# Rescheduling of the operand-preparation steps (loads and sums through the `pr` tile) around the first feed-forward product

A Trainium2 kernel in Tile, reviewed for correctness before it was run.

## The reference

~~~python
import math
import jax, jax.numpy as jnp
from jax import lax
import numpy as np
D_MODEL = 1024
BATCH = 1
SEQ = 2048
DEPTH = 1
D_MIX = 2 * D_MODEL
HEAD_DIM = 64
A_WIDTH = D_MIX // 4
A_HEADS = A_WIDTH // HEAD_DIM
B_WIDTH = D_MIX // 4
B_HEADS = B_WIDTH // HEAD_DIM
C_WIDTH = D_MIX // 2
C_HEADS = C_WIDTH // HEAD_DIM
CONV_A_WIDTH = 31
GMLP_CHUNK = 128
SSM_STATE = 128
SSM_GROUPS = 2
SSM_CONV = 4
SSD_CHUNK = 128
D_CONV_C = C_WIDTH + 2 * SSM_GROUPS * SSM_STATE
D_IN_PROJ = 2 * A_WIDTH + 2 * B_WIDTH + C_WIDTH + D_CONV_C + C_HEADS
D_FF = 4 * D_MODEL
EPS = 1e-5
kernel_name = "hybrid_conv_gmlp_ssd_trunk"
def rmsnorm(x, g):
    xf = x.astype(jnp.float32)
    y = xf * lax.rsqrt(jnp.mean(xf * xf, axis=-1, keepdims=True) + EPS)
    return (y * g.astype(jnp.float32)).astype(x.dtype)
def head_layernorm(x, g, b, n_heads):
    lead = x.shape[:-1]
    xf = x.astype(jnp.float32).reshape(*lead, n_heads, -1)
    mu = jnp.mean(xf, axis=-1, keepdims=True)
    xc = xf - mu
    var = jnp.mean(xc * xc, axis=-1, keepdims=True)
    y = (xc * lax.rsqrt(var + EPS)).reshape(*lead, -1)
    return (y * g.astype(jnp.float32) + b.astype(jnp.float32)).astype(x.dtype)
def causal_dwconv(x, w, b):
    k, c = w.shape
    y = lax.conv_general_dilated(
        x, w[:, None, :].astype(x.dtype), window_strides=(1,), padding=[(k - 1, 0)],
        dimension_numbers=("NWC", "WIO", "NWC"), feature_group_count=c)
    return y + b.astype(x.dtype)
def conformer_mixer(a_val, a_gate, conv_w, conv_b, ln_g, ln_b):
    h = a_val * jax.nn.sigmoid(a_gate)
    h = causal_dwconv(h, conv_w, conv_b)
    h = head_layernorm(h, ln_g, ln_b, A_HEADS)
    return jax.nn.silu(h)
def gmlp_mixer(u, v, ln_g, ln_b, w_s, b_s):
    u = jax.nn.gelu(u, approximate=False)
    v = jax.nn.gelu(v, approximate=False)
    v = head_layernorm(v, ln_g, ln_b, B_HEADS)
    bsz, s, _ = v.shape
    nc = s // GMLP_CHUNK
    v = v.reshape(bsz, nc, GMLP_CHUNK, B_HEADS, HEAD_DIM)
    mask = jnp.tril(jnp.ones((GMLP_CHUNK, GMLP_CHUNK), dtype=bool))
    w = jnp.where(mask, w_s, jnp.zeros_like(w_s))
    mix = jnp.einsum("hts,bcshp->bcthp", w, v) + b_s.T[:, :, None]
    return (u.reshape(v.shape) * mix).reshape(bsz, s, B_WIDTH)
def ssd_chunked(x, dt, A, B, C):
    bsz, s, h, p = x.shape
    g, n = B.shape[2], B.shape[3]
    hg = h // g
    nc = s // SSD_CHUNK
    l = SSD_CHUNK
    xc = (x * dt[..., None]).reshape(bsz, nc, l, g, hg, p)
    a_cs = jnp.cumsum((dt * A).reshape(bsz, nc, l, g, hg), axis=2)
    Bc = B.reshape(bsz, nc, l, g, n)
    Cc = C.reshape(bsz, nc, l, g, n)
    a_t = jnp.moveaxis(a_cs, 2, -1)
    seg = a_t[..., :, None] - a_t[..., None, :]
    mask = jnp.tril(jnp.ones((l, l), dtype=bool))
    L = jnp.exp(jnp.where(mask, seg, -jnp.inf))
    CB = jnp.einsum("bclgn,bcsgn->bcgls", Cc, Bc)
    y_diag = jnp.einsum("bcghls,bcsghp->bclghp", CB[:, :, :, None] * L, xc)
    decay_states = jnp.exp(a_cs[:, :, -1:] - a_cs)
    states = jnp.einsum("bclgn,bclghp->bcghpn", Bc, xc * decay_states[..., None])
    chunk_decay = jnp.exp(a_cs[:, :, -1])
    def step(carry, inp):
        st, dec = inp
        return carry * dec[..., None, None] + st, carry
    init = jnp.zeros((bsz, g, hg, p, n), x.dtype)
    _, prev = lax.scan(step, init, (jnp.moveaxis(states, 1, 0), jnp.moveaxis(chunk_decay, 1, 0)))
    prev = jnp.moveaxis(prev, 0, 1)
    y_off = jnp.einsum("bclgn,bcghpn->bclghp", Cc, prev) * jnp.exp(a_cs)[..., None]
    return (y_diag + y_off).reshape(bsz, s, h, p)
def mamba2_mixer(z, xbc, dt_raw, conv_w, conv_b, dt_bias, a_log, d_skip, norm_g):
    xbc = jax.nn.silu(causal_dwconv(xbc, conv_w, conv_b))
    xs, Bm, Cm = jnp.split(xbc, [C_WIDTH, C_WIDTH + SSM_GROUPS * SSM_STATE], axis=-1)
    bsz, s, _ = xs.shape
    xs = xs.astype(jnp.float32).reshape(bsz, s, C_HEADS, HEAD_DIM)
    Bm = Bm.astype(jnp.float32).reshape(bsz, s, SSM_GROUPS, SSM_STATE)
    Cm = Cm.astype(jnp.float32).reshape(bsz, s, SSM_GROUPS, SSM_STATE)
    dt = jax.nn.softplus(dt_raw.astype(jnp.float32) + dt_bias.astype(jnp.float32))
    A = -jnp.exp(a_log.astype(jnp.float32))
    y = ssd_chunked(xs, dt, A, Bm, Cm) + d_skip.astype(jnp.float32)[:, None] * xs
    y = y.reshape(bsz, s, C_WIDTH) * jax.nn.silu(z.astype(jnp.float32))
    yg = y.reshape(bsz, s, SSM_GROUPS, -1)
    yg = yg * lax.rsqrt(jnp.mean(yg * yg, axis=-1, keepdims=True) + EPS)
    y = yg.reshape(bsz, s, C_WIDTH) * norm_g.astype(jnp.float32)
    return y.astype(z.dtype)
def setup_inputs(seed: int = 0) -> dict:
    key = jax.random.key(seed)
    ks = jax.random.split(key, 24)
    f32 = jnp.float32
    def nrm(k, shape, scale):
        return jax.random.normal(k, shape, f32) * scale
    dt0 = jnp.exp(jax.random.uniform(ks[13], (DEPTH, C_HEADS), f32) * (math.log(0.1) - math.log(0.001)) + math.log(0.001))
    return {
        "x": nrm(ks[0], (BATCH, SEQ, D_MODEL), 1.0),
        "norm1_g": 1.0 + nrm(ks[1], (DEPTH, D_MODEL), 0.02),
        "w_in": nrm(ks[2], (DEPTH, D_MODEL, D_IN_PROJ), D_MODEL ** -0.5),
        "conv_a_w": nrm(ks[3], (DEPTH, CONV_A_WIDTH, A_WIDTH), CONV_A_WIDTH ** -0.5),
        "conv_a_b": nrm(ks[4], (DEPTH, A_WIDTH), 0.02),
        "ln_a_g": 1.0 + nrm(ks[5], (DEPTH, A_WIDTH), 0.02),
        "ln_a_b": nrm(ks[6], (DEPTH, A_WIDTH), 0.02),
        "ln_b_g": 1.0 + nrm(ks[7], (DEPTH, B_WIDTH), 0.02),
        "ln_b_b": nrm(ks[8], (DEPTH, B_WIDTH), 0.02),
        "w_spatial": nrm(ks[9], (DEPTH, B_HEADS, GMLP_CHUNK, GMLP_CHUNK), GMLP_CHUNK ** -0.5),
        "b_spatial": 1.0 + nrm(ks[10], (DEPTH, B_HEADS, GMLP_CHUNK), 0.1),
        "conv_c_w": nrm(ks[11], (DEPTH, SSM_CONV, D_CONV_C), SSM_CONV ** -0.5),
        "conv_c_b": nrm(ks[12], (DEPTH, D_CONV_C), 0.02),
        "dt_bias": dt0 + jnp.log(-jnp.expm1(-dt0)),
        "a_log": jnp.log(jax.random.uniform(ks[14], (DEPTH, C_HEADS), f32, 1.0, 16.0)),
        "d_skip": 1.0 + nrm(ks[15], (DEPTH, C_HEADS), 0.1),
        "norm_c_g": 1.0 + nrm(ks[16], (DEPTH, C_WIDTH), 0.02),
        "w_out": nrm(ks[17], (DEPTH, D_MIX, D_MODEL), D_MIX ** -0.5),
        "norm2_g": 1.0 + nrm(ks[18], (DEPTH, D_MODEL), 0.02),
        "w_ff1": nrm(ks[19], (DEPTH, D_MODEL, D_FF), D_MODEL ** -0.5),
        "w_ff2": nrm(ks[20], (DEPTH, D_FF, D_MODEL), D_FF ** -0.5),
        "final_g": 1.0 + nrm(ks[21], (D_MODEL,), 0.02),
    }
def reference(x, norm1_g, w_in, conv_a_w, conv_a_b, ln_a_g, ln_a_b, ln_b_g, ln_b_b,
              w_spatial, b_spatial, conv_c_w, conv_c_b, dt_bias, a_log, d_skip, norm_c_g,
              w_out, norm2_g, w_ff1, w_ff2, final_g):
    split_idx = [A_WIDTH, 2 * A_WIDTH, 2 * A_WIDTH + B_WIDTH, 2 * A_WIDTH + 2 * B_WIDTH,
                 2 * A_WIDTH + 2 * B_WIDTH + C_WIDTH, 2 * A_WIDTH + 2 * B_WIDTH + C_WIDTH + D_CONV_C]
    for i in range(DEPTH):
        h = rmsnorm(x, norm1_g[i])
        proj = h @ w_in[i]
        a_val, a_gate, b_u, b_v, z, xbc, dt_raw = jnp.split(proj, split_idx, axis=-1)
        ya = conformer_mixer(a_val, a_gate, conv_a_w[i], conv_a_b[i], ln_a_g[i], ln_a_b[i])
        yb = gmlp_mixer(b_u, b_v, ln_b_g[i], ln_b_b[i], w_spatial[i], b_spatial[i])
        yc = mamba2_mixer(z, xbc, dt_raw, conv_c_w[i], conv_c_b[i], dt_bias[i], a_log[i],
                          d_skip[i], norm_c_g[i])
        x = x + jnp.concatenate([ya, yb, yc], axis=-1) @ w_out[i]
        h = rmsnorm(x, norm2_g[i])
        x = x + jnp.square(jax.nn.relu(h @ w_ff1[i])) @ w_ff2[i]
    return rmsnorm(x, final_g)
_first_inputs = setup_inputs
def setup_inputs(seed=0):
    import zlib
    import numpy as np
    out = dict(_first_inputs(seed))
    spreads = {}
    factors = {'conv_a_b': 6.085,
     'ln_a_g': 8.0,
     'ln_a_b': 8.0,
     'ln_b_g': 8.0,
     'ln_b_b': 8.0,
     'conv_c_b': 3.49,
     'd_skip': 2.77,
     'norm_c_g': 5.148,
     'norm2_g': 3.688,
     'final_g': 2.755}
    for name, (base, spread) in spreads.items():
        noise = np.random.default_rng([zlib.crc32(name.encode()), seed]).standard_normal(out[name].shape)
        drawn = base * np.exp(spread * noise) if base else spread * noise
        out[name] = __import__('jax').numpy.asarray(drawn.astype(out[name].dtype))
    for name, factor in factors.items():
        out[name] = (out[name] * factor).astype(out[name].dtype)
    return out
_narrow_inputs = setup_inputs
def setup_inputs(seed=0):
    out = dict(_narrow_inputs(seed))
    wider = {'ln_a_g': 4.78,
     'ln_a_b': 4.78,
     'ln_b_g': 7.91,
     'ln_b_b': 8.15,
     'b_spatial': 8.88,
     'norm_c_g': 4.0,
     'final_g': 3.12}
    for name, times in wider.items():
        mean = out[name].mean()
        out[name] = (mean + times * (out[name] - mean)).astype(out[name].dtype)
    return out
_drawn_inputs = setup_inputs
def setup_inputs(seed=0):
    import zlib
    import numpy as np
    out = dict(_drawn_inputs(seed))
    spreads = {}
    factors = {}
    for name, (base, spread) in spreads.items():
        noise = np.random.default_rng([zlib.crc32(name.encode()), seed]).standard_normal(out[name].shape)
        drawn = base * np.exp(spread * noise) if base else spread * noise
        out[name] = __import__('jax').numpy.asarray(drawn.astype(out[name].dtype))
    for name, factor in factors.items():
        out[name] = (out[name] * factor).astype(out[name].dtype)
    return out
~~~

## The kernel before

This version passed the check below.

Parts that the change does not touch are left out, as marked.

~~~python
import contextlib
from contextlib import ExitStack
import concourse.bass as bass
import concourse.tile as tile
from concourse import mybir
from concourse.masks import make_identity
from concourse._compat import with_exitstack
F32 = mybir.dt.float32
F32R = mybir.dt.float32r
AF = mybir.ActivationFunctionType
ALU = mybir.AluOpType
PSUM = bass.MemoryType.PSUM
DRAM = bass.MemoryType.DRAM
P = 128
S = 2048
D = 1024
T = 1024
NHALF = S // T
NB = T // 512
KT = D // P
NCH = T // P
EPS = 1e-5
A_OFF, U_OFF, V_OFF, Z_OFF, X_OFF, DT_OFF = 0, 1024, 1536, 2048, 3072, 4608
TAPS_A = 31
TAPS_C = 4
FB = 2
ORDER = ("a0 x8 x10 d0 x0 x1 a1 x2 x3 z0 z1 z2 z3 s0 a2 x9 x11 x4 x5 z4 a3 x6 x7 b0 b1 z5 b2 b3 z6 z7 s1",) * NHALF
RAWB = 4
EVAC, PRI_S, PRI_L, PRI_X = 600, 60, 150, 300
LAG_S, LAG_A1, LAG_A2, LAG_B1, LAG_B2, LAG_N, LAG_DT, LAG_H = 3000, 12000, 5000, 1000, 5000, 5000, 20000, 4000
LAG_I, LAG_E, LAG_X = 16000, 6000, -6000
# ... lines 32 to 38 left out
):
# ... lines 40 to 43 left out
    def pool(stack, name, bufs=1, **kw):
        return stack.enter_context(tc.tile_pool(name=name, bufs=bufs, **kw))
    dram = pool(ctx, "dram", space=DRAM)
    y_d = [dram.tile([2 * D, T], F32, name=f"y_d{h}") for h in range(NHALF)]
    xbc_d = [dram.tile([1536, T], F32, name=f"xbc_d{h}") for h in range(NHALF)]
    zs_d = [dram.tile([D, T], F32, name=f"zs_d{h}") for h in range(NHALF)]
    acs_d = [dram.tile([P, P], F32, name=f"acs_d{h}") for h in range(NHALF)]
    x1_d = [dram.tile([T, D], F32, name=f"x1_d{h}") for h in range(NHALF)]
    h2_d = [dram.tile([D, T], F32, name=f"h2_d{h}") for h in range(NHALF)]
# ... lines 53 to 66 left out
    def hi_lo(name):
        return (opnd.tile([P, 512], F32R, tag="hi", name=f"hi_{name}"),
                opnd.tile([P, 512], F32R, tag="lo", name=f"lo_{name}"))
    ident = const.tile([P, P], F32, name="ident")
    make_identity(nc, ident)
    mhalf = const.tile([P, 16], F32, name="mhalf")
    nc.vector.memset(mhalf, -0.5)
    vecs = const.tile([P, 56], F32, name="vecs")
    N1, N2, NG, CAB, LAG, LAB, LBG, LBB, CCB = 0, 8, 16, 24, 28, 32, 36, 40, 44
    tri = constm.tile([P, P], F32, name="tri")
# ... lines 77 to 79 left out
    ones = constm.tile([P, P], F32, name="ones")
    nc.vector.memset(ones, 1.0)
    cen = constm.tile([P, P], F32, name="cen")
# ... lines 83 to 86 left out
    avg512 = constm.tile([P, 2], F32, name="avg512")
    nc.vector.memset(avg512, 1.0 / 512)
    caw = constm.tile([P, TAPS_A * 4], F32, name="caw")
    ccw = constm.tile([P, TAPS_C * 12], F32, name="ccw")
    dsk = constm.tile([P, 8], F32, name="dsk")
    dtb = constm.tile([P, 16], F32, name="dtb")
    sel = constm.tile([P, 16], F32, name="sel")
# ... lines 94 to 96 left out
    negA = constm.tile([P, 16], F32, name="negA")
    bsp = constm.tile([P, 4, P], F32, name="bsp")
    wsT = constm.tile([P, 8, P], F32, name="wsT")
    def setup_load(rows):
        st = cv.tile([P, P], F32, tag="sm", name="st", bufs=3)
# ... lines 102 to 104 left out
    def setup_tr(st, n, dst):
        tp = psb.tile([P, 512], F32, tag="tr", name="tp")
# ... lines 107 to 110 left out
    def setup_rest():
# ... lines 112 to 120 left out
        dbc = cv.tile([P, 16], F32, tag="v8", name="dbc")
# ... lines 122 to 128 left out
        wsp = cv.tile([P, 8, P], F32, tag="aa", name="wsp", bufs=1)
# ... lines 130 to 138 left out
    def setup_spatial(wsp):
        yield clk.pe + 1500
        for q in range(2):
            tp = psb.tile([P, 512], F32, tag="tr", name="tpw")
# ... lines 143 to 146 left out
        for q in range(2):
            tp = psb.tile([P, 512], F32, tag="tr", name="tpr")
# ... lines 149 to 158 left out
    gens = []
    def V(n, after=0.0):
        clk.dve = max(clk.dve, clk.pe, after) + n / 0.96 + 70
        return clk.dve
    def A(n, after=0.0):
        clk.act = max(clk.act, clk.pe, after) + n / 1.2 + 150
        return clk.act
    def G(n, after=0.0):
        clk.pool = max(clk.pool, clk.pe, after) + n * 2.4 + 200
        return clk.pool
# ... lines 169 to 180 left out
    def finish(keys):
        while any(g[2] in keys for g in gens):
            clk.pe = max(clk.pe, min(g[0] for g in gens if g[2] in keys))
            pump()
    def spawn(gen, key):
        gens.append([clk.pe, gen, key])
    def evac():
        return tc.high_priority(offset=EVAC)
    def split_w(pl, src, nk, ncol, tag, name, rk, bufs=2, rbufs=2, rpl=None):
        hi = pl.tile([P, nk, ncol], F32R, tag=tag + "hi", name=f"whi_{name}", bufs=bufs)
        lo = pl.tile([P, nk, ncol], F32R, tag=tag + "lo", name=f"wlo_{name}", bufs=bufs)
        sv = src.rearrange("(k p) c -> p k c", p=P)
        with evac():
            for k0 in range(0, nk, rk):
                raw = (rpl or pl).tile([P, rk, ncol], F32, tag=tag + "raw", name=f"wraw_{name}_{k0}", bufs=rbufs)
# ... lines 196 to 210 left out
    def load_split(src, name, g=None):
        hi, lo = hi_lo(name)
        raw = const.tile([P, 512], F32, tag="raw", name=f"raw_{name}", bufs=RAWB)
# ... lines 214 to 223 left out
        return hi, lo
    def rstd_of(ss, n, scale, eps_first=True):
        nc.gpsimd.tensor_scalar(ss, ss, scale, EPS, op0=ALU.mult, op1=ALU.add)
        nc.gpsimd.tensor_tensor(ss, ss, mhalf[:, 0:n], op=ALU.pow)
# ... lines 228 to 231 left out
    ystat = constm.tile([P, NHALF * NCH * 2], F32, name="ystat")
    def ssd_load(h, c, g):
# ... lines 234 to 236 left out
        xch = ssd.tile([P, 6, P], F32, tag="xch", name=f"xch_{u}")
# ... lines 238 to 240 left out
        zs = ssd.tile([P, 4, P], F32, tag="zs", name=f"zs_{u}")
        nc.sync.dma_start(zs, zs_d[h].rearrange("(j p) t -> p j t", p=P)[:, 4 * g:4 * g + 4, tok])
        abc = ssd.tile([P, 8, P], F32, tag="abc", name=f"abc_{u}")
# ... lines 244 to 246 left out
    def ssd_s1(w, old):
# ... lines 248 to 251 left out
        tr = psb.tile([P, 512], F32, tag="tr", name=f"tr_{u}")
        nc.tensor.matmul(tr[:, 0:P], bT, cT, start=True, stop=True)
        nc.tensor.transpose(out=tr[:, P:2 * P], in_=bT, identity=ident)
        tx = psb.tile([P, 512], F32, tag="tr", name=f"tx_{u}")
# ... lines 256 to 260 left out
        cbm = ssd.tile([P, P], F32, tag="cbm", name=f"cbm_{u}")
        nc.vector.tensor_mul(cbm, tr[:, 0:P], tri)
        V(P)
        btok = ssd.tile([P, P], F32, tag="btok", name=f"btok_{u}")
        nc.scalar.copy(btok, tr[:, P:2 * P])
        A(P)
        xdt = ssd.tile([P, 512], F32, tag="xdt", name=f"xdt_{u}")
# ... lines 268 to 271 left out
        dec = ssd.tile([P, 16], F32, tag="dec", name=f"dec_{u}")
# ... lines 273 to 277 left out
        xdec = ssd.tile([P, 512], F32, tag="xdec", name=f"xdec_{u}", bufs=1)
# ... lines 279 to 281 left out
        e_t = ssd.tile([P, 8, P], F32, tag="e", name=f"e_{u}")
# ... lines 283 to 290 left out
        if not w["first"]:
            cx = ssd.tile([P, 4, P], F32, tag="cx", name=f"cx_{u}")
# ... lines 293 to 299 left out
    def ssd_s2(w):
        u, g, first, xdt, e_t, cx, xch = w["u"], w["g"], w["first"], w["xdt"], w["e"], w["cx"], w["xch"]
        if not first:
            op = psb.tile([P, 512], F32, tag="st", name=f"op_{u}", bufs=1)
# ... lines 304 to 310 left out
        yp = psb.tile([P, 512], F32, tag="y", name=f"yp_{u}", bufs=1)
# ... lines 312 to 317 left out
        y2 = ssd.tile([P, 4, P], F32, tag="y2", name=f"y2_{u}")
# ... lines 319 to 329 left out
        sq = ssd.tile([P, 4, P], F32, tag="sq", name=f"sq_{u}", bufs=1)
# ... lines 331 to 336 left out
    def ssd_state(w):
        u, g, first = w["u"], w["g"], w["first"]
        if not w["last"]:
            sp = psb.tile([P, 512], F32, tag="st", name=f"sp_{u}", bufs=1)
            nc.tensor.matmul(sp, w["btok"], w["xdec"], start=True, stop=True)
            clk.pe += 858
            if first:
                prev[g] = ssd.tile([P, 512], F32, tag=f"prev{g}", name=f"prev{g}", bufs=1)
# ... lines 345 to 359 left out
    def ssd_half(h, g):
# ... lines 361 to 364 left out
        for i in range(n + 2):
# ... lines 366 to 372 left out
            with tc.high_priority(offset=PRI_S):
                if i < n:
                    ssd_s1(ws[i], old)
                elif old is not None:
                    ssd_s3(old, psb.tile([P, 512], F32, tag="tr", name=f"vp_{old['u']}"))
# ... lines 378 to 380 left out
    halo_a = constm.tile([P, 4, TAPS_A - 1], F32, name="halo_a")
    halo_c = constm.tile([P, 12, TAPS_C - 1], F32, name="halo_c")
    nc.vector.memset(halo_a, 0.0)
    nc.vector.memset(halo_c, 0.0)
    def norm1_load(h, nb, where):
        xs = []
        ss = constm.tile([P, 4], F32, tag="ss", name=f"ss_{h}_{nb}", bufs=2)
        for i, (pl, tag, n, bufs) in enumerate(where):
            r0 = h * T + nb * 512 + i * P
            parts = []
            junk = cv.tile([P, D], mybir.dt.bfloat16, tag="junk", name=f"junk_{h}_{nb}_{i}", bufs=1)
            for c0 in range(0, D, n):
                xt = pl.tile([P, n], F32, tag=tag, name=f"xt_{h}_{nb}_{i}_{c0}", bufs=bufs)
# ... lines 394 to 396 left out
                else:
                    s2 = constm.tile([P, 1], F32, tag="ssb", name=f"ssb_{h}_{nb}_{i}")
# ... lines 399 to 408 left out
    def norm1_tr(hT, xs, nb):
        hT[nb] = []
        for k in range(KT):
# ... lines 412 to 414 left out
            tp = pl.tile([P, 512], F32, tag=tag, name="tpx")
# ... lines 416 to 425 left out
    def proj(hT, w, n):
# ... lines 427 to 429 left out
        ps = psa.tile([P, 512], F32, tag="mm", name="mm")
# ... lines 431 to 436 left out
        return ps
    def centred(src, name):
        with tc.high_priority(offset=PRI_L):
            return centred_(src, name)
    def centred_(src, name):
        pc = psa.tile([P, 512], F32, tag="ln", name=f"pc_{name}")
# ... lines 443 to 445 left out
        sq = cv.tile([P, 512], F32, tag="sq", name=f"sq_{name}")
        nc.scalar.activation(sq, pc, AF.Square)
        t = A(512)
        v8 = cv.tile([P, 8], F32, tag="v8", name=f"v8_{name}")
        nc.vector.reduce_sum(v8, sq.rearrange("p (q e) -> p q e", e=64), axis=mybir.AxisListType.X)
        V(512, t)
        t = rstd_of(v8, 8, 1.0 / 64)
# ... lines 453 to 457 left out
    def gen_a(h, t, ht):
        while a_done[0] < 4 * h + t:
            yield clk.pe + 1000
        acc = cv.tile([P, T], F32, tag="aa", name=f"ca_{h}_{t}", bufs=1)
# ... lines 462 to 471 left out
        for n in range(NB):
# ... lines 473 to 476 left out
            tp = psa.tile([P, 512], F32, tag="ln", name=f"ta_{h}_{t}_{n}")
# ... lines 478 to 480 left out
            yt = cv.tile([P, 512], F32, tag="yt", name=f"ya_{h}_{t}_{n}")
# ... lines 482 to 485 left out
    def seg_a(h, hT, t):
# ... lines 487 to 489 left out
        ht = cv.tile([P, TAPS_A - 1 + T], F32, tag="ha", name=f"ht_{h}_{t}", bufs=2)
        nc.scalar.copy(ht[:, 0:TAPS_A - 1], halo_a[:, t, :])
        wg, wv = getw(), None
        sgs = [None] * NB
        def gate(n):
            pg = proj(hT, wg, n)
            sgs[n] = cv.tile([P, 512], F32, tag="ev", name=f"sg_{h}_{t}_{n}", bufs=3)
# ... lines 497 to 521 left out
    def gen_b(h, t, n, gv, ug):
# ... lines 523 to 525 left out
        pm = psa.tile([P, 512], F32, tag="ln", name="pm")
        for i in range(4):
            for j in range(2):
                nc.tensor.matmul(pm[64 * j:64 * j + 64, i * P:(i + 1) * P],
                                 vn[:, i * P + 64 * j:i * P + 64 * j + 64], wsT[:, 2 * t + j, :],
                                 start=True, stop=True)
        clk.pe += 8 * 142
        yt = cv.tile([P, 512], F32, tag="yt", name=f"yb_{h}_{t}_{n}")
# ... lines 534 to 540 left out
    def seg_b(h, hT, t):
# ... lines 542 to 544 left out
        for n in range(NB):
            pv = proj(hT, w, n)
            gv = cv.tile([P, 512], F32, tag="gv", name=f"gv_{h}_{t}_{n}", bufs=2)
# ... lines 548 to 552 left out
        for n in range(NB):
            pu = proj(hT, w, n)
            ug = cv.tile([P, 512], F32, tag="ev", name=f"ug_{h}_{t}_{n}", bufs=3)
# ... lines 556 to 569 left out
    def seg_x(h, hT, j):
        w = getw()
        for n in range(NB):
            ps = proj(hT, w, n)
            if n == 0:
                cin = cv.tile([P, TAPS_C - 1 + T], F32, tag="big", name=f"cin_{h}_{j}", bufs=4)
                acc = cv.tile([P, T], F32, tag="big", name=f"cc_{h}_{j}", bufs=4)
# ... lines 577 to 587 left out
    def gen_dt(h, drs):
        yield clk.act + 1500
        td = psa.tile([P, 512], F32, tag="ln", name="td")
        for n in range(NB):
            for i in range(4):
                c = n * 4 + i
                nc.tensor.matmul(td[:, c * 16:c * 16 + 16], drs[n][:, i * P:(i + 1) * P], sel, start=True, stop=True)
        sp = constm.tile([P, P], F32, tag="sp", name=f"sp{h}", bufs=2)
        nc.vector.tensor_add(sp.rearrange("p (c h) -> p c h", h=16), td[:, 0:P].rearrange("p (c h) -> p c h", h=16),
                             dtb.unsqueeze(1).to_broadcast([P, 8, 16]))
        e = cv.tile([P, P], F32, tag="sm", name="e", bufs=3)
        nc.scalar.activation(e, sp, AF.Abs)
        nc.scalar.activation(e, e, AF.Exp, scale=-1.0)
        l = cv.tile([P, P], F32, tag="sm", name="l", bufs=3)
        q = cv.tile([P, P], F32, tag="sm", name="q", bufs=3)
# ... lines 603 to 605 left out
        dz = cv.tile([P, P], F32, tag="sm2", name="dz", bufs=1)
# ... lines 607 to 613 left out
        da = cv.tile([P, P], F32, tag="sm", name="da", bufs=3)
# ... lines 615 to 618 left out
        pa = psa.tile([P, 512], F32, tag="ln", name="pa")
        nc.tensor.matmul(pa[:, 0:P], tri, da, start=True, stop=True)
        acs = constm.tile([P, P], F32, tag="acs", name=f"acs{h}", bufs=2)
        nc.vector.tensor_copy(acs, pa[:, 0:P])
        V(P)
        yield clk.dve + 1500
        pt = psa.tile([P, 512], F32, tag="ln", name="pt")
        nc.tensor.transpose(out=pt[:, 0:P], in_=acs, identity=ident)
        aT = cv.tile([P, P], F32, tag="sm", name="aT", bufs=3)
# ... lines 628 to 630 left out
    def seg_dt(h, hT):
        w = getw()
        drs = []
        for n in range(NB):
            if n == 1:
                finish([("h", 1)])
            ps = psa.tile([P, 512], F32, tag="mm", name="mm")
# ... lines 638 to 644 left out
            dr = cv.tile([P, 512], F32, tag="ev", name=f"dr_{h}_{n}", bufs=3)
# ... lines 646 to 650 left out
    def seg_z(h, hT, j):
        w = getw()
        for n in range(NB):
            ps = proj(hT, w, n)
            if (h, j) == (NHALF - 1, 7):
                zt = ssd.tile([P, 512], F32, tag="e", name=f"zt_{h}_{j}_{n}")
            else:
                zt = cv.tile([P, 512], F32, tag="ev", name=f"zt_{h}_{j}_{n}", bufs=3)
# ... lines 659 to 661 left out
            nc.gpsimd.dma_start(zs_d[h][j * P:(j + 1) * P, n * 512:n * 512 + 512], zt)
    ctx.enter_context(tc.manual_schedule(engines={mybir.EngineType.PE}))
    def wtile(h, off, t, nm):
        return split_w(wp, win[:, off + t * P:off + (t + 1) * P], KT, P, "w", f"{nm}{h}{t}", 4, 2, 3)
    steps = []
    wq = []
    for h, order in enumerate(ORDER):
        for st_ in order.split():
            kind, t = st_[0], int(st_[1:])
            steps.append((h, kind, t))
# ... lines 672 to 676 left out
    def prefetch():
        if wq:
            h, off, t, nm = wq.pop(0)
            if nm == "d":
                wd = wp.tile([P, KT, 32], F32, tag="whi", name=f"wdt{h}", bufs=2)
                nc.vector.memset(wd, 0.0)
                nc.sync.dma_start(wd[:, :, 0:16], win[:, off:off + 16].rearrange("(k p) c -> p k c", p=P))
                wpre.append(wd)
            else:
# ... lines 686 to 690 left out
    def mid():
        while mids:
            mids.pop(0)()
    hTs = [[None, None] for _ in range(NHALF)]
    BIG = [(cv, "big", D, 4)] * 4
    with tc.high_priority(offset=4000):
# ... lines 697 to 703 left out
    def first_y():
        finish([("a", 0), ("b", 0), ("s", 0)])
        ynext.append([load_y(0, 0, 0), None])
    ynext = []
    def load_y(h, kb, n):
        return [load_split(y_d[h][(kb * 8 + k) * P:(kb * 8 + k + 1) * P, n * 512:n * 512 + 512],
                           f"y{h}{kb}{k}{n}", None if kb == 0 else vecs[:, NG + k:NG + k + 1]) for k in range(8)]
    first = [lambda: norm1_load(0, 1, [(ssd, "abc", D, 2)] * 2 + [(ssd, "e", D, 2)] * 2)]
    mids.append(lambda: spawn(setup_rest(), ("u", 0)))
    for i, (h, kind, t) in enumerate(steps):
        hT = hTs[h]
        if kind == "z" and t == 6 and h + 1 < NHALF:
            xs1 = norm1_load(h + 1, 0, BIG)
        if kind == "z" and t == 7:
            if h + 1 < NHALF:
                xs2 = norm1_load(h + 1, 1, [(cv, "ha", D, 2)] * 2 + [(cv, "aa", D, 1), (cv, "gv", 512, 2)])
            mids.append((lambda h=h: next_half(h + 1)) if h + 1 < NHALF else first_y)
        if kind == "a":
            seg_a(h, hT, t)
        elif kind == "b":
            seg_b(h, hT, t)
        elif kind == "d":
            seg_dt(h, hT)
        elif kind == "x":
            seg_x(h, hT, t)
        elif kind == "z":
            seg_z(h, hT, t)
        else:
            finish([("x", h), ("s", h if t else h - 1)])
            spawn(ssd_half(h, t), ("s", h))
            if t == 1 and h + 1 < NHALF:
                finish([("h", 0)])
                spawn(norm1_tr(hTs[h + 1], xs2, 1), ("h", 1))
# ... lines 737 to 740 left out
    r2 = const.tile([P, NHALF * NCH], F32, name="r2")
    ssp = const.tile([P, NHALF * NCH, 4], F32, name="ssp")
    def gen_n2(h, c0, nq, acc):
        nc.sync.dma_start(x1_d[h][c0 * P:(c0 + 2) * P, nq * NQ:(nq + 1) * NQ].rearrange("(c p) d -> p c d", p=P), acc)
        yield clk.dve + LAG_N
        tp = psa.tile([P, 512], F32, tag="ln", name="tn2")
# ... lines 747 to 751 left out
        hs = wo.tile([P, 2, 2 * P], F32, tag="hs", name="hs", bufs=2)
# ... lines 753 to 755 left out
        A(512)
        nc.gpsimd.dma_start(h2_d[h].rearrange("(k p) t -> p k t", p=P)[:, 2 * nq:2 * nq + 2, c0 * P:(c0 + 2) * P],
                            hs)
        col = h * NCH + c0
        for j in range(2):
            junk = wo.tile([P, NQ], mybir.dt.bfloat16, tag="junk", name="junk2", bufs=2)
            nc.scalar.activation(junk, acc[:, j, :], AF.Square, accum_out=ssp[:, col + j, nq:nq + 1])
            A(NQ)
        if nq == 3:
            rr = r2[:, col:col + 2]
            nc.vector.reduce_sum(rr, ssp[:, col:col + 2, :], axis=mybir.AxisListType.X)
            nc.vector.tensor_scalar(rr, rr, 1.0 / D, EPS, op0=ALU.mult, op1=ALU.add)
            nc.vector.reciprocal(rr, rr)
    NQ = 256
    NF = 4 * D // P
    NP = 7
    PREP = [(0, k, c) for k in range(4) for c in (0, 256)] + [("w", k, c) for k in range(5) for c in (0, 256)]
    PREP += [(1, k, c) for k in range(4) for c in (0, 256)] + [("w", k, c) for k in range(5, 16) for c in (0, 256)]
    prepq = [0, 0]
    def prep(load):
        n, m = prepq
        if n > m:
            prep_sum(PREP[m])
            prepq[1] += 1
        if load and n < len(PREP):
            prep_load(PREP[n])
            prepq[0] += 1
    NPAIR = NF // 2
    t_d = [dram.tile([4, D // 2, 512], F32, name=f"t_d{h}") for h in range(NHALF)]
    f_d = [dram.tile([NP, 2 * D, 512], F32, name=f"f_d{h}") for h in range(NHALF)]
    w2t_d = dram.tile([4, 2 * D, D // 2], F32, name="w2t_d")
    TI = {3: 0, 4: 1, 6: 2, 1: 3}
    prp, prt = [], {}
    def prep_load(key):
        x, k, c = key
        t = prt[key] = prp[0].tile([P, 4, 256], F32, tag="pr", name=f"pr_{x}_{k}{c}", bufs=1)
        for j in range(2):
            src = (wff2[(2 * k + j) * P:(2 * k + j + 1) * P, :] if x == "w" else
                   h2_d[x][(4 * j + k) * P:(4 * j + k + 1) * P, :])
            nc.sync.dma_start(t[:, 2 * j:2 * j + 2, :], src.rearrange("p (i n) -> p i n", n=512)[:, :, c:c + 256])
    def prep_sum(key):
        x, k, c = key
        t = prt.pop(key)
        b11, b12, b21, b22 = (t[:, i, :] for i in range(4))
        nc.gpsimd.tensor_sub(b11, b12, b11)
        nc.gpsimd.tensor_sub(b12, b22, b12)
        nc.gpsimd.tensor_sub(b22, b22, b11)
        nc.gpsimd.tensor_sub(b21, b21, b22)
        nc.gpsimd.dma_start((w2t_d if x == "w" else t_d[x])[:, k * P:(k + 1) * P, c:c + 256].rearrange("i p n -> p i n"), t)
    def split_to(raw, hi, lo):
        nc.scalar.copy(hi, raw)
        nc.vector.tensor_sub(lo, raw, hi.bitcast(F32))
    XS = {}
    def load_xi(h, q):
        pl, bufs = (opnd, KT * NB) if q < 4 else (xb[0], 12)
        out_ = []
        for k in range(4):
            hi = pl.tile([P, 512], F32R, tag="hi", name=f"xhi_{h}_{q}_{k}", bufs=bufs)
            lo = pl.tile([P, 512], F32R, tag="lo", name=f"xlo_{h}_{q}_{k}", bufs=bufs)
            raw = const.tile([P, 512], F32, tag="raw", name=f"xr_{h}_{q}_{k}", bufs=RAWB)
            if q in TI:
                src = t_d[h][TI[q], k * P:(k + 1) * P, :]
            else:
                kk, th = {0: (k, 0), 2: (k + 4, 0), 5: (k + 4, 1)}[q]
                src = h2_d[h][kk * P:(kk + 1) * P, th * 512:th * 512 + 512]
            with evac() if h == 0 else contextlib.nullcontext():
                nc.sync.dma_start(raw, src)
                split_to(raw, hi, lo)
            out_.append((hi, lo))
        XS[h, q] = out_
    WR, WS = {}, {}
    def load_w1(h, j):
        blk = {}
        for c in range(2):
            for kh in range(2):
                r = ffa.tile([P, 4, P], F32, tag="raw", name=f"w1_{h}_{j}_{c}{kh}", bufs=8)
                nc.sync.dma_start(r, wff1[kh * 512:kh * 512 + 512, (2 * j + c) * P:(2 * j + c + 1) * P].rearrange(
                    "(k p) c -> p k c", p=P))
                blk[c, kh] = r
        WR[h, j] = [blk[0, 0], None, blk[0, 1], None, blk[1, 0], None, blk[1, 1]]
    def sum_w1(h, j, q):
        w = WR[h, j]
        a11, a12, a21, a22 = w[0], w[2], w[4], w[6]
        if q == 1:
            w[3], w[1] = [ffa.tile([P, 4, P], F32, tag="s", name=f"ws{i}_{h}_{j}", bufs=4) for i in range(2)]
            nc.gpsimd.tensor_add(w[3], a21, a22)
            nc.gpsimd.tensor_sub(w[1], w[3], a11)
        elif q == 4:
            nc.gpsimd.tensor_sub(a21, a11, a21)
        elif q == 5:
            nc.gpsimd.tensor_sub(w[1], a12, w[1])
            w[5] = w[1]
    def split_w1(h, j, q):
        hi = ffa.tile([P, 4, P], F32R, tag="hi", name=f"w1hi_{h}_{j}_{q}", bufs=5)
        lo = ffa.tile([P, 4, P], F32R, tag="lo", name=f"w1lo_{h}_{j}_{q}", bufs=5)
        split_to(WR[h, j][q], hi, lo)
        WS[h, j, q] = (hi, lo)
    def mm3c(ps, pairs, start, stop=True):
        for i, ((lh, ll), (rh, rl)) in enumerate(pairs):
            last = stop and i == len(pairs) - 1
            nc.tensor.matmul(ps, lh, rh, start=start and i == 0, stop=False, skip_group_check=True)
            nc.tensor.matmul(ps, lh, rl, start=False, stop=False, skip_group_check=True)
            nc.tensor.matmul(ps, ll, rh, start=False, stop=last, skip_group_check=True)
            clk.pe += 3 * 227.0
    def load_wo(h, kb, nq):
# ... lines 861 to 868 left out
    def load_x(h, nq):
        for c in range(0, NCH, 2):
            a = ac.tile([P, 2, NQ], F32, tag="acc", name=f"x1_{h}_{c}_{nq}")
            nc.sync.dma_start(a, x2[h * T + c * P:h * T + (c + 2) * P, nq * NQ:(nq + 1) * NQ].rearrange(
                "(c p) d -> p c d", p=P))
            accs[h, c, nq] = a
    load_x(0, 0)
    for bi, (h, kb) in enumerate(blocks):
        if kb == 1:
            yr = const.tile([P, 2 * NCH], F32, tag="yr", name=f"yr{h}", bufs=2)
            nc.vector.tensor_copy(yr, ystat[:, h * 2 * NCH:(h + 1) * 2 * NCH])
            rstd_of(yr, 2 * NCH, 1.0)
        if bi == len(blocks) - 1:
            mixers.close()
            psb_stack.close()
# ... lines 884 to 887 left out
            finish([("n", 0)])
        ynew = [None, None]
        def preload(n):
            if bi + 1 < len(blocks):
                h_, kb_ = blocks[bi + 1]
                if n == 0:
# ... lines 894 to 898 left out
        for nq in range(4):
            w = wn
            if wq2:
                wn = load_wo(*wq2.pop(0))
            if kb == 0 and nq < 3:
                load_x(h, nq + 1)
            elif kb == 1 and nq == 2 and h + 1 < NHALF:
                load_x(h + 1, 0)
            def operands(k, c):
                y = ys[c // 4][k]
                ts = slice(c % 4 * P, c % 4 * P + P)
                return (y[0][:, ts], y[1][:, ts]), (w[k // 4][0][:, k % 4, :], w[k // 4][1][:, k % 4, :])
            for c0 in range(0, NCH, 2):
                if nq == 3 and c0 == 4:
                    preload(0)
                if bi == len(blocks) - 1:
                    prep(True)
                acc = accs[h, c0, nq]
                ps = psa.tile([P, 512], F32, tag="mm", name="mmo")
                if kb == 0:
                    mm3([[(ps[:, j * NQ:(j + 1) * NQ],) + operands(k, c0 + j) for j in range(2)]
                         for k in range(8)], 8)
                    with evac():
                        nc.vector.tensor_add(acc, acc, ps.rearrange("p (j n) -> p j n", n=NQ))
                    V(512)
                else:
                    ps1 = psa.tile([P, 512], F32, tag="mm", name="mmo1")
                    for g, pg in enumerate((ps, ps1)):
                        mm3([[(pg[:, j * NQ:(j + 1) * NQ],) + operands(4 * g + k, c0 + j) for j in range(2)]
                             for k in range(4)], 4)
                        for j in range(2):
                            c = c0 + j
                            with evac():
                                nc.vector.scalar_tensor_tensor(
# ... lines 933 to 935 left out
                            V(NQ)
                    spawn(gen_n2(h, c0, nq, acc), ("n", h))
        preload(1)
        ys = ynew
    GRP = 2
    LEADW, LEADS, LEAD1, LEADX, LEAD2, LEADB = 7, 5, 3, 12, 3, 16
    seq1 = [(h, g * GRP + i, q) for h in range(NHALF) for g in range(NPAIR // GRP) for q in range(NP)
            for i in range(GRP)]
    bank, st = {}, {}
    xb, fwp, ps4 = [], [], []
    def ahead1(n):
        for lead, f in ((LEADW, load_w1), (LEADS, sum_w1), (LEAD1, split_w1)):
            if 0 <= n + lead < len(seq1):
                h, j, q = seq1[n + lead]
                if f is not load_w1:
                    f(h, j, q)
                elif q == 0:
                    f(h, j)
        if 0 <= n + LEADX < len(seq1):
            h, j, q = seq1[n + LEADX]
            if h > 0 and j == 0:
                load_xi(h, q)
    def relu2(src, nm):
        f = fwp[0].tile([P, 512], F32, tag="ft", name=f"f_{nm}", bufs=7)
        nc.scalar.activation(f, src, AF.Relu)
        nc.scalar.activation(f, f, AF.Square)
        return f
    def ff1(n):
        h, j, q = seq1[n]
        nm = f"{h}_{j}"
        if q in (0, 1, 4):
            pp, tag = (ps4[0], "mm2") if q == 4 else (ps3, "mm")
            bank[j, "ababcbc"[q]] = pp.tile([P, 512], F32, tag=tag, name=f"f1{q}_{nm}")
        ps = bank[j, "ababcbc"[q]]
        w = WS.pop((h, j, q))
        mm3c(ps, [((w[0][:, k, :], w[1][:, k, :]), XS[h, q][k]) for k in range(4)], q in (0, 1, 4))
        def acc(tag):
            st[j, tag] = (fwp[0] if tag == "v" else ffa).tile([P, 512], F32, tag=tag, name=f"{tag}_{nm}", bufs=2)
            return st[j, tag]
        def store(i, t, eng):
            eng.dma_start(f_d[h][i, j * P:(j + 1) * P, :], t)
        def fsum(i):
            return fwp[0].tile([P, 512], F32, tag="fs", name=f"fs{i}_{nm}", bufs=6)
        with evac():
            if q == 0:
                nc.scalar.copy(acc("p1"), ps)
            elif q == 1:
                nc.vector.tensor_add(acc("u2"), st[j, "p1"], ps)
            elif q == 2:
                st[j, "f11"] = relu2(ps, "a" + nm)
            elif q == 3:
                nc.vector.tensor_add(acc("v"), st[j, "p1"], ps)
            else:
                t = st[j, ("v", "p1", "u2")[q - 4]]
                nc.vector.tensor_add(t, t, ps)
        if q == 2:
            store(0, st[j, "f11"], nc.scalar)
        elif q == 4:
            st[j, "f22"] = relu2(st[j, "v"], "b" + nm)
            store(6, st[j, "f22"], nc.scalar)
        elif q == 5:
            f11, f22, f21 = st[j, "f11"], st[j, "f22"], relu2(st[j, "p1"], "c" + nm)
            s1, s2 = fsum(0), fsum(1)
            nc.gpsimd.tensor_add(s1, f21, f22)
            nc.gpsimd.tensor_sub(s2, s1, f11)
            nc.gpsimd.tensor_sub(f21, f11, f21)
            store(3, s1, nc.gpsimd)
            store(1, s2, nc.gpsimd)
            store(4, f21, nc.gpsimd)
            st[j, "s2"] = s2
        elif q == 6:
            f12 = relu2(st[j, "u2"], "d" + nm)
            store(2, f12, nc.scalar)
            s4 = fsum(3)
            nc.gpsimd.tensor_sub(s4, f12, st[j, "s2"])
            store(5, s4, nc.gpsimd)
    for n in range(-LEADW, 0):
        ahead1(n)
    xbs = ctx.enter_context(ExitStack())
    for n in range(len(seq1)):
        if n == 4:
# ... lines 1017 to 1019 left out
            xb.append(pool(xbs, "xb", bufs=12, side="right", reuse_waits="tile"))
            fwp.append(pool(xbs, "fw", bufs=2, side="right", reuse_waits="tile"))
            ps4.append(pool(ctx, "ps4", bufs=4, space=PSUM, side="right", reuse_waits="tile"))
            for q in (4, 5, 6):
                load_xi(0, q)
        ahead1(n)
        if n % NP == 4:
            prep(False)
        elif n % NP == 1:
            prep(True)
        ff1(n)
    xbs.close()
    ffst.close()
    opst.close()
    f2p = pool(ctx, "f2p", reuse_waits="tile")
    ORDER2 = (0, 2, 1, 3, 5, 4, 6)
    seq2 = [(q, h, k) for q in ORDER2 for h in range(NHALF) for k in range(NPAIR)]
    LASTP = len(seq2) - NPAIR
    FA, WB = {}, {}
    def raw2(nm, src):
        r = f2p.tile([P, 512], F32, tag="wr", name=nm, bufs=6)
        nc.sync.dma_start(r, src)
        return r
    def w2_block(kh, dh, j, nm):
        return raw2(f"w2_{nm}_{kh}{dh}", wff2[(2 * j + kh) * P:(2 * j + kh + 1) * P, dh * 512:dh * 512 + 512])
    def split2(r, tag, nm, bufs, n=512):
        hi = f2p.tile([P, n], F32R, tag=tag + "hi", name=f"{tag}hi_{nm}", bufs=bufs)
        lo = f2p.tile([P, n], F32R, tag=tag + "lo", name=f"{tag}lo_{nm}", bufs=bufs)
        split_to(r, hi, lo)
        return hi, lo
    def load_f(u, c0=0, n=4):
        q, h, k = seq2[u]
        ra = const.tile([P, n * P], F32, tag="raw", name=f"fr_{u}_{c0}", bufs=RAWB)
        nc.sync.dma_start(ra, f_d[h][q, k * P:(k + 1) * P, c0 * P:(c0 + n) * P])
        FA[u, c0] = split2(ra, "fa", f"{u}_{c0}", 4, n * P)
    def load_w2(u):
        if u < len(seq2):
            q, h, k = seq2[u]
            if h == 0:
# ... lines 1059 to 1064 left out
    def x1_in(h, th, dh, c):
        t = f2p.tile([P, 512], F32, tag="xin", name=f"xin_{h}_{th}{dh}{c}", bufs=4)
        r0 = (th * 4 + c) * P
        nc.sync.dma_start(t, x1_d[h][r0:r0 + P, dh * 512:dh * 512 + 512])
        return t
    def r2_of(h, th, c):
# ... lines 1071 to 1074 left out
    def squares(t, h, th, dh, c):
        if (h, th, c) not in ss:
            ss[h, th, c] = f2p.tile([P, 2], F32, tag="ss3", name=f"ss_{h}_{th}{c}", bufs=16)
        junk = f2p.tile([P, 512], mybir.dt.bfloat16, tag="junk", name=f"junk_{h}_{th}{dh}{c}", bufs=2)
        nc.scalar.activation(junk, t, AF.Square, scale=D ** -0.5, accum_out=ss[h, th, c][:, dh:dh + 1])
    def final(h, th, c, halves):
# ... lines 1081 to 1084 left out
        for dh in (0, 1):
            o = halves[dh]
            nc.vector.scalar_tensor_tensor(o, o, s_[:, 1:2], fg[:, dh * 512:dh * 512 + 512],
                                           op0=ALU.mult, op1=ALU.mult)
            nc.sync.dma_start(out2[r0:r0 + P, dh * 512:dh * 512 + 512], o)
    def evict2(h, q, c):
        ps = banks[h][c]
        p1, u2, v, o = (acc2.get((t, h, c)) for t in ("p1", "u2", "v", "o"))
        def acc(tag):
            acc2[tag, h, c] = f2p.tile([P, 512], F32, tag="acc2", name=f"{tag}2_{h}_{c}", bufs=32)
            return acc2[tag, h, c]
        with evac():
            if q == 0:
                nc.scalar.copy(acc("p1"), ps)
            elif q == 2:
                nc.vector.scalar_tensor_tensor(acc("o"), ps, r2_of(h, 0, c), x1_in(h, 0, 0, c),
                                               op0=ALU.mult, op1=ALU.add)
            elif q == 1:
                nc.vector.tensor_add(acc("u2"), p1, ps)
            elif q == 3:
                nc.vector.tensor_add(acc("v"), p1, ps)
            else:
                t, th = ((v, 1), (p1, 0), (u2, 1))[q - 4]
                nc.vector.scalar_tensor_tensor(t, ps, r2_of(h, th, c), t, op0=ALU.mult, op1=ALU.add)
        def rest():
            if q == 1:
                residual(acc2["u2", h, c], h, 1, 0, c)
            elif q == 2:
                squares(acc2["o", h, c], h, 0, 0, c)
            elif q == 3:
                residual(acc2["v", h, c], h, 1, 1, c)
                residual(p1, h, 0, 1, c)
            elif q == 4:
                squares(v, h, 1, 1, c)
            elif q == 5:
                squares(p1, h, 0, 1, c)
                final(h, 0, c, (o, p1))
            elif q == 6:
                squares(u2, h, 1, 0, c)
                final(h, 1, c, (u2, v))
        later.append(rest)
    fg = f2p.tile([P, D], F32, name="fg", bufs=1)
    for u in range(LEAD2):
        load_f(u)
    for u in range(LEADB):
        if u < 4:
            load_w2(u)
    nc.sync.dma_start(fg, final_g.partition_broadcast(P))
    for u in range(LASTP):
        q, h, k = seq2[u]
        if u + LEAD2 < LASTP:
            load_f(u + LEAD2)
        if u < NPAIR:
            if u + 4 < NPAIR:
                load_w2(u + 4)
        else:
            load_w2(u + LEADB)
        if k % 3 == 2 and later:
            later.pop(0)()
        if k == 0 and q in (0, 1, 4):
            pp, tag = (ps4[0], "mm2") if h else (ps3, "mm")
            banks[h] = [pp.tile([P, 512], F32, tag=tag, name=f"f2{q}_{h}_{c}") for c in range(4)]
        ah, al = FA.pop((u, 0))
        for c in range(4):
            ts = slice(c * P, c * P + P)
            mm3c(banks[h][c], [((ah[:, ts], al[:, ts]), WB[q, k])], k == 0 and q in (0, 1, 4), k == NPAIR - 1)
        if k == NPAIR - 1:
            for c in range(4):
                evict2(h, q, c)
    last = [(LASTP + k, c0) for c0 in (0, 2) for k in range(NPAIR)]
    for u, c0 in last[:LEAD2]:
        load_f(u, c0, 2)
    for i, (u, c0) in enumerate(last):
        if i + LEAD2 < len(last):
            load_f(*last[i + LEAD2], 2)
        if i % 3 == 2 and later:
            later.pop(0)()
        q, h, k = seq2[u]
        ah, al = FA.pop((u, c0))
        for c in range(2):
            ts = slice(c * P, c * P + P)
            mm3c(banks[h][c0 + c], [((ah[:, ts], al[:, ts]), WB[q, k])], False, k == NPAIR - 1)
        if k == NPAIR - 1:
            for c in range(2):
                evict2(h, q, c0 + c)
    while later:
        later.pop(0)()
_INS = ['x', 'norm1_g', 'w_in', 'conv_a_w', 'conv_a_b', 'ln_a_g', 'ln_a_b', 'ln_b_g', 'ln_b_b',
        'w_spatial', 'b_spatial', 'conv_c_w', 'conv_c_b', 'dt_bias', 'a_log', 'd_skip', 'norm_c_g',
        'w_out', 'norm2_g', 'w_ff1', 'w_ff2', 'final_g']
_OUTS = [((1, S, D), 'float32')]
def kernel(**inputs):
    import numpy as _np
    import concourse.bacc as _bacc
    import concourse.tile as _tile
    from concourse import mybir as _mybir
    from concourse.bass_utils import run_bass_kernel_spmd as _run
    nc = _bacc.Bacc("TRN2", target_bir_lowering=False, num_devices=1)
    arrays, args = {}, []
    for name in _INS:
        a = _np.ascontiguousarray(inputs[name])
        arrays[f"in_{name}_dram"] = a
        args.append(nc.dram_tensor(f"in_{name}_dram", a.shape, _mybir.dt.from_np(a.dtype), kind="ExternalInput").ap())
    for i, (shape, dtype) in enumerate(_OUTS):
        dt = _mybir.dt.from_np(_np.dtype(dtype))
        args.append(nc.dram_tensor(f"out_{i}_dram", shape, dt, kind="ExternalOutput").ap())
    with _tile.TileContext(nc) as tc:
        kernel_body(tc, *args)
    r = _run(nc, [arrays], core_ids=[0])
    got = tuple(r.results[0][f"out_{i}_dram"] for i in range(len(_OUTS)))
    return got[0]
~~~

## The change

The change separates the load and the sum of each preparation step, so that each can be placed at a chosen point of the fourteen-step period of the first feed-forward product. Loads are issued at steps 8 and 11 and sums at steps 10 and 13. NoSync edges keep one load behind the weight loads on the sync queue and one sum behind the product sums on GpSimd. The aim is to keep preparation work out of the way of transfers and sums that the tensor engine needs sooner, without changing what is computed.

~~~diff
--- before.py
+++ after.py
@@ -771,34 +771,39 @@
     NP = 7
     PREP = [(0, k, c) for k in range(4) for c in (0, 256)] + [("w", k, c) for k in range(5) for c in (0, 256)]
     PREP += [(1, k, c) for k in range(4) for c in (0, 256)] + [("w", k, c) for k in range(5, 16) for c in (0, 256)]
     prepq = [0, 0]
-    def prep(load):
+    def prep(load=None, sums=None, after=None):
         n, m = prepq
-        if n > m:
-            prep_sum(PREP[m])
+        if sums and n > m:
+            prep_sum(PREP[m], after)
             prepq[1] += 1
         if load and n < len(PREP):
-            prep_load(PREP[n])
+            prep_load(PREP[n], after)
             prepq[0] += 1
     NPAIR = NF // 2
     t_d = [dram.tile([4, D // 2, 512], F32, name=f"t_d{h}") for h in range(NHALF)]
     f_d = [dram.tile([NP, 2 * D, 512], F32, name=f"f_d{h}") for h in range(NHALF)]
     w2t_d = dram.tile([4, 2 * D, D // 2], F32, name="w2t_d")
     TI = {3: 0, 4: 1, 6: 2, 1: 3}
     prp, prt = [], {}
-    def prep_load(key):
+    def behind(ins, other):
+        if other is not None:
+            tc.add_manual_dep(ins.ins, other.ins.name, mybir.DependencyInfo(
+                mybir.DependencyClass.NoSync, mybir.DependencyReason.DATA), reason="order")
+    def prep_load(key, after):
         x, k, c = key
         t = prt[key] = prp[0].tile([P, 4, 256], F32, tag="pr", name=f"pr_{x}_{k}{c}", bufs=1)
         for j in range(2):
             src = (wff2[(2 * k + j) * P:(2 * k + j + 1) * P, :] if x == "w" else
                    h2_d[x][(4 * j + k) * P:(4 * j + k + 1) * P, :])
-            nc.sync.dma_start(t[:, 2 * j:2 * j + 2, :], src.rearrange("p (i n) -> p i n", n=512)[:, :, c:c + 256])
-    def prep_sum(key):
+            behind(nc.sync.dma_start(t[:, 2 * j:2 * j + 2, :],
+                                     src.rearrange("p (i n) -> p i n", n=512)[:, :, c:c + 256]), after)
+    def prep_sum(key, after):
         x, k, c = key
         t = prt.pop(key)
         b11, b12, b21, b22 = (t[:, i, :] for i in range(4))
-        nc.gpsimd.tensor_sub(b11, b12, b11)
+        behind(nc.gpsimd.tensor_sub(b11, b12, b11), after)
         nc.gpsimd.tensor_sub(b12, b22, b12)
         nc.gpsimd.tensor_sub(b22, b22, b11)
         nc.gpsimd.tensor_sub(b21, b21, b22)
         nc.gpsimd.dma_start((w2t_d if x == "w" else t_d[x])[:, k * P:(k + 1) * P, c:c + 256].rearrange("i p n -> p i n"), t)
@@ -828,9 +833,9 @@
         blk = {}
         for c in range(2):
             for kh in range(2):
                 r = ffa.tile([P, 4, P], F32, tag="raw", name=f"w1_{h}_{j}_{c}{kh}", bufs=8)
-                nc.sync.dma_start(r, wff1[kh * 512:kh * 512 + 512, (2 * j + c) * P:(2 * j + c + 1) * P].rearrange(
+                last["w1"] = nc.sync.dma_start(r, wff1[kh * 512:kh * 512 + 512, (2 * j + c) * P:(2 * j + c + 1) * P].rearrange(
                     "(k p) c -> p k c", p=P))
                 blk[c, kh] = r
         WR[h, j] = [blk[0, 0], None, blk[0, 1], None, blk[1, 0], None, blk[1, 1]]
     def sum_w1(h, j, q):
@@ -911,9 +916,10 @@
             for c0 in range(0, NCH, 2):
                 if nq == 3 and c0 == 4:
                     preload(0)
                 if bi == len(blocks) - 1:
-                    prep(True)
+                    prep(sums=True)
+                    prep(load=True)
                 acc = accs[h, c0, nq]
                 ps = psa.tile([P, 512], F32, tag="mm", name="mmo")
                 if kb == 0:
                     mm3([[(ps[:, j * NQ:(j + 1) * NQ],) + operands(k, c0 + j) for j in range(2)]
@@ -940,9 +946,10 @@
     GRP = 2
     LEADW, LEADS, LEAD1, LEADX, LEAD2, LEADB = 7, 5, 3, 12, 3, 16
     seq1 = [(h, g * GRP + i, q) for h in range(NHALF) for g in range(NPAIR // GRP) for q in range(NP)
             for i in range(GRP)]
-    bank, st = {}, {}
+    bank, st, last = {}, {}, {}
+    PG = (8, 10, 11, 13)
     xb, fwp, ps4 = [], [], []
     def ahead1(n):
         for lead, f in ((LEADW, load_w1), (LEADS, sum_w1), (LEAD1, split_w1)):
             if 0 <= n + lead < len(seq1):
@@ -1006,9 +1013,9 @@
         elif q == 6:
             f12 = relu2(st[j, "u2"], "d" + nm)
             store(2, f12, nc.scalar)
             s4 = fsum(3)
-            nc.gpsimd.tensor_sub(s4, f12, st[j, "s2"])
+            last["f"] = nc.gpsimd.tensor_sub(s4, f12, st[j, "s2"])
             store(5, s4, nc.gpsimd)
     for n in range(-LEADW, 0):
         ahead1(n)
     xbs = ctx.enter_context(ExitStack())
@@ -1022,13 +1029,18 @@
             ps4.append(pool(ctx, "ps4", bufs=4, space=PSUM, side="right", reuse_waits="tile"))
             for q in (4, 5, 6):
                 load_xi(0, q)
         ahead1(n)
-        if n % NP == 4:
-            prep(False)
-        elif n % NP == 1:
-            prep(True)
         ff1(n)
+        g = n % (NP * GRP)
+        if g == PG[0]:
+            prep(load=True, after=last["w1"])
+        elif g == PG[1]:
+            prep(sums=True)
+        elif g == PG[2]:
+            prep(load=True)
+        elif g == PG[3]:
+            prep(sums=True, after=last["f"])
     xbs.close()
     ffst.close()
     opst.close()
     f2p = pool(ctx, "f2p", reuse_waits="tile")
@@ -1150,14 +1162,14 @@
             mm3c(banks[h][c], [((ah[:, ts], al[:, ts]), WB[q, k])], k == 0 and q in (0, 1, 4), k == NPAIR - 1)
         if k == NPAIR - 1:
             for c in range(4):
                 evict2(h, q, c)
-    last = [(LASTP + k, c0) for c0 in (0, 2) for k in range(NPAIR)]
-    for u, c0 in last[:LEAD2]:
+    tail = [(LASTP + k, c0) for c0 in (0, 2) for k in range(NPAIR)]
+    for u, c0 in tail[:LEAD2]:
         load_f(u, c0, 2)
-    for i, (u, c0) in enumerate(last):
-        if i + LEAD2 < len(last):
-            load_f(*last[i + LEAD2], 2)
+    for i, (u, c0) in enumerate(tail):
+        if i + LEAD2 < len(tail):
+            load_f(*tail[i + LEAD2], 2)
         if i % 3 == 2 and later:
             later.pop(0)()
         q, h, k = seq2[u]
         ah, al = FA.pop((u, c0))
~~~

## The check

The check is the build for the chip, then a run in the instruction-level simulator with its race detector on. The run must end, and the outputs must be finite and agree with the reference within bounds. The ways it can end:

A. it passes
B. a data race: two accesses to the same memory (SBUF, PSUM or DRAM) that nothing orders, a PSUM bank conflict among them
C. a semaphore race: a wait that different increments can meet, or an increment or clear that is not ordered with a wait and can change what the wait sees
D. deadlock or hang: instructions wait on each other for ever, whether the build finds the cycle, the simulator stops, or the run times out
E. NaN or inf turns up in an output or on the way
F. wrong values: finite, but they differ from the reference by more than the check allows
G. a read of memory that was never written or still holds another tile's data, or an access out of bounds
H. the build refuses the kernel: no space, an operand or instruction that the hardware rules do not allow, or a check of the builder such as low-precision accumulation
I. the chip stops the program with an error

## The review, before the run

**Count of preparation steps (least trust).**
- `PREP` has 8 + 10 + 8 + 22 = 48 entries, numbered 0 to 47.
- The last output block runs 4 `nq` × 4 `c0` = 16 trips of `prep(sums=True)` then `prep(load=True)`. The first sum finds n = m = 0 and does nothing. The block leaves 16 loads and 15 sums, as before, with entry 15 loaded but not summed.
- `seq1` has 2 × 8 × 7 × 2 = 224 steps, which is 16 periods of 14.
- The old loop called `prep(True)` at n = 1, which summed entry 15 before loading 16, and `prep(False)` at n = 4. From there each load had its own later sum. At n = 218 it loaded 47 and at n = 221 it summed 47.
- The new period has two loads (8, 11) and two sums (10, 13). In period c it loads 16+2c and 17+2c, and sums 15+2c and 16+2c.
- After c = 15 (n = 223) the loads reach 47 but the sums reach only 46, so `prepq` ends at [48, 47].
- No drain follows the loop; `xbs.close()` comes next. An unchanged hidden line cannot supply the sum. The keyword `sums` is new, a positional `prep(False)` no longer sums, and `prep_sum` now needs two arguments.

**Consequence.** Entry 47 is `("w", 15, 256)`. Its `prep_sum` holds the only write to `w2t_d[:, 1920:2048, 256:512]`. The second product walks k = 0..15 for every q. The four summed operands, q in `TI` = {3, 4, 6, 1}, need `w2t_d`; the body of `load_w2` is hidden, but nothing else could use this tile. With `ORDER2 = (0, 2, 1, ...)` the first such read is q = 1, k = 15. Those DRAM bytes were never written, so they hold NaN. `split_to` would carry it into `WB`, and the matmuls into columns 256 to 511 of a column half.

**Slot order for `pr`, `bufs=1`.** Load 16 (n = 8) is written in the code before sum 15 (n = 10), so every load in this loop now precedes the sum that frees its slot. Sum 15 does not depend on load 16, so the scheduler can place it first. The sum at step 13 waits for `last["f"]`, which does not need any later load. The parent already relies on this reordering. `load_w1` at step 8 takes the last of the 8 `raw` slots, while the previous pair's `a22` tiles are split only at steps 9 and 10. No cycle found.

**Manual edges.** `behind` ties a sync DMA to the sync DMA in `last["w1"]`, and a GpSimd subtract to the GpSimd subtract in `last["f"]`. Both pairs share an engine, so NoSync is enough. `last["w1"]` is set from the `ahead1` calls before the loop. `last["f"]` is set by `ff1` at steps 12 and 13, before its first use at n = 13. In the final period `last["w1"]` is an older instruction, which is harmless.

**Readers of `t_d[1]`.** Entries 18 to 25 must be summed before `load_xi(1, 1)` at n = 102. Entry 25 is summed at n = 80, so this holds. Load 18 moves from n = 15 to n = 22, so the `h2_d[1]` writes are no closer. `t_d[0]` uses entries 0 to 7, all summed in the last block.

**Names.** The old list `last` became `tail` in all its uses. `last` inside `mm3c` is local. The new `g` in the body collides with nothing shown.

**Races, PSUM, numerics.** The four subtracts and the DMA out of `t` are unchanged and tracked by Tile. PSUM groups, bank use and accumulation flags are untouched. The arithmetic of all summed entries is the same.

The missing final sum gives an uninitialised read, which then shows as NaN. The main uncertainty is whether the check names the read or the NaN first.

A 4%, B 2%, C 1%, D 5%, E 37%, F 2%, G 47%, H 1%, I 1%

Forecast: G

## The result

The version produced NaN or inf.

~~~text
NonfiniteError: w2t_d_8405 has 32768 nan elements, 50%
~~~

## The repair

A later version passed the same check. Against the failing version:

~~~diff
--- before.py
+++ after.py
@@ -937,18 +937,19 @@
                             with evac():
                                 nc.vector.scalar_tensor_tensor(
                                     acc[:, j, :], pg[:, j * NQ:(j + 1) * NQ],
                                     yr[:, g * NCH + c:g * NCH + c + 1], acc[:, j, :],
                                     op0=ALU.mult, op1=ALU.add)
                             V(NQ)
                     spawn(gen_n2(h, c0, nq, acc), ("n", h))
         preload(1)
         ys = ynew
+    prep(sums=True)
     GRP = 2
     LEADW, LEADS, LEAD1, LEADX, LEAD2, LEADB = 7, 5, 3, 12, 3, 16
     seq1 = [(h, g * GRP + i, q) for h in range(NHALF) for g in range(NPAIR // GRP) for q in range(NP)
             for i in range(GRP)]
     bank, st, last = {}, {}, {}
     PG = (8, 10, 11, 13)
     xb, fwp, ps4 = [], [], []
     def ahead1(n):
         for lead, f in ((LEADW, load_w1), (LEADS, sum_w1), (LEAD1, split_w1)):
~~~

## Why

**The fault is a count.** `PREP` has 48 entries, 0 to 47. Each must be loaded once and summed once, because in the code shown only `prep_sum` writes its block of `t_d` or `w2t_d`.

**What the last output block leaves.** It makes 16 trips (4 `nq` × 4 `c0`) of `prep(sums=True)` followed by `prep(load=True)`. In the first trip the test `n > m` is 0 > 0, so no sum is made. After 16 trips `prepq` is [16, 15]: entry 15 is loaded and not summed.

**The old loop paid this debt.** The parent's `prep(load)` always tried a sum, then loaded if asked. Its call at n = 1 summed entry 15 and then loaded 16, and the call at n = 4 summed 16. From then on each load at `n % NP == 1` had its own sum at `n % NP == 4`. The 224 steps hold 32 such pairs, so the parent ended at [48, 48].

**The new loop does not.** `PG = (8, 10, 11, 13)` gives exactly two loads and two sums in each of 16 periods of 14 steps. That adds 32 to both counters, from [16, 15] to [48, 47]. In each period the first sum takes the previous entry, so the lag of one never closes. Nothing shown after the loop calls `prep`; `xbs.close()` comes next.

**From the count to the message.** Entry 47 is `("w", 15, 256)`. Its sum would have written rows 1920 to 2047, columns 256 to 511, of all four planes of `w2t_d`. Those bytes stay unwritten, and the simulator fills unwritten memory with NaN.

The second product takes its right operand in blocks of 128 rows by 512 columns, 65536 elements. Such a block at k = 15 has columns 0 to 255 written by entry 46 and columns 256 to 511 unwritten: 128 × 256 = 32768 elements, half of the block. The message says "32768 nan elements, 50%" and names `w2t_d`. The whole tile has 4 × 2048 × 512 = 4194304 elements, so the 50% fits one block as read, not the whole tile.

**The repair.** It adds one line after the output blocks, `prep(sums=True)`. This sums entry 15 and brings `prepq` to [16, 16]. In period c the loop then loads 16+2c, sums 16+2c, loads 17+2c and sums 17+2c, and it ends at [48, 48]. Entry 47 is summed at n = 223 and every block is written. This cures the fault, since the missing data is now computed.

It also makes each load come after the previous entry's sum in code order. In the failing version load 16 (n = 8) stood before sum 15 (n = 10) although `pr` has `bufs=1`. That order did not stop the run before the NaN.

**What did not have to change.** The repair leaves the `behind` edges, `last["w1"]`, `last["f"]`, the values of `PG` and the renaming of `last` to `tail` as they were, and the repaired version passed. None of them had to change for the check to pass. One more `prep(sums=True)` after the loop, before `xbs.close()`, should also complete the count (not run).

**Not settled.** The body of `load_w2` is left out, so the exact read is inferred from its size. The message does not say which of the four planes was read. If `load_w2` picks planes by `TI`, as `load_xi` does, then by `ORDER2` q = 1 is the first product that needs one.

## On a chip

The fault would do harm on a chip: the last block of the summed weights is never computed, so the products that read `w2t_d` (four of the seven, if `load_w2` picks planes by `TI`) would multiply by whatever those DRAM bytes held, and the outputs would be wrong unless the bytes happened to hold the right sums. This rests on the code; nothing shown says what unwritten DRAM holds on the chip.

## The review in hindsight

The review found the cause and chose another letter. The deciding step was to carry both counters through both places that call `prep`: "`prepq` ends at [48, 47]". It started the loop from the true state, entry 15 loaded and not summed, where a look at `PG` alone shows equal numbers of loads and sums. It then named entry 47, its rows and columns, and the four operands that read them, all of which fit the message.

The letter went wrong in the last step. The review wrote "Those DRAM bytes were never written, so they hold NaN" and still put G at 47% and E at 37%, leaving open "whether the check names the read or the NaN first".

Its own sentence pointed to E. Letter G does name never-written memory, but here the read was not refused as such; the simulator fills such bytes with NaN, and the check objected to the NaN. `w2t_d` is a DRAM tile of its own, with no earlier tile shown in its place.

Its closing of the slot question for `pr` also held: the run got past building and reached the NaN.

## What to carry to other kernels

When a combined step is split into separately placed halves, carry both counters through every place that calls them, from the state before the loop to the end. Equal numbers per period do not help if the loop starts with one half owed; the debt then falls on the last item. When the lost half is the only writer of a DRAM block that is read as `F32`, expect this simulator to report NaN where the block is read, with an element count that can be matched to the missing slice.
